# A change to a kernel

A Trainium2 kernel in Tile. Each change is traced through the code before it is run; then its result is given, and at the end why.

## The inputs

From the reference program:

~~~python
D_MODEL = 1024
BATCH = 1
SEQ = 256
DEPTH = 2
HEAD_DIM = 64
N_HEADS_A = 8
N_HEADS_B = 8
N_HEADS_C = 8
N_HEADS_D = 8
MOBA_BLOCK = 256
MOBA_TOPK = 3
MOBA_Q_CHUNK = 32
DILATED_BRANCHES = ((128, 1), (512, 4), (2048, 16))
Q_BLOCK = 128
MLA_Q_RANK = 256
MLA_KV_RANK = 256
MLA_NOPE_DIM = 64
MLA_ROPE_DIM = 32
MLA_V_DIM = 64
ROPE_THETA = 10000.0
REL_BUCKETS = 32
REL_MAX_DIST = 2048
D_FF = 2816
CONV_WIDTH = 3
NORM_EPS = 1e-6
N_EVEN = (DEPTH + 1) // 2
N_ODD = DEPTH // 2
AB_IN = 3 * HEAD_DIM * (N_HEADS_A + N_HEADS_B)
AB_OUT = HEAD_DIM * (N_HEADS_A + N_HEADS_B)
CD_IN = MLA_Q_RANK + MLA_KV_RANK + MLA_ROPE_DIM + 3 * HEAD_DIM * N_HEADS_D
CD_OUT = MLA_V_DIM * N_HEADS_C + HEAD_DIM * N_HEADS_D
kernel_name = 'hybrid_moba_dilated_mla_stickbreaking'
_drawn_inputs = setup_inputs
def setup_inputs(seed: int = 0) -> dict:
    key = jax.random.key(seed)
    ks = jax.random.split(key, 24)
    f32 = jnp.float32
    def dense(k, shape, fan_in, gain=1.0):
        return jax.random.normal(k, shape, f32) * (gain * fan_in ** -0.5)
    def gain(k, shape):
        return 1.0 + 0.05 * jax.random.normal(k, shape, f32)
    return {
        'x': jax.random.normal(ks[0], (BATCH, SEQ, D_MODEL), f32),
        'c': jax.random.normal(ks[1], (BATCH, D_MODEL), f32),
        'rel_bias': 0.5 * jax.random.normal(ks[2], (N_HEADS_A + N_HEADS_B, REL_BUCKETS), f32),
        'ada_w': dense(ks[3], (DEPTH, D_MODEL, 6 * D_MODEL), D_MODEL, 0.5),
        'ada_b': 0.02 * jax.random.normal(ks[4], (DEPTH, 6 * D_MODEL), f32),
        'mix_pre_g': gain(ks[5], (DEPTH, D_MODEL)),
        'mix_post_g': gain(ks[6], (DEPTH, D_MODEL)),
        'ffn_pre_g': gain(ks[7], (DEPTH, D_MODEL)),
        'ffn_post_g': gain(ks[8], (DEPTH, D_MODEL)),
        'ab_w_in': dense(ks[9], (N_EVEN, D_MODEL, AB_IN), D_MODEL),
        'ab_w_out': dense(ks[10], (N_EVEN, AB_OUT, D_MODEL), AB_OUT),
        'cd_w_in': dense(ks[11], (N_ODD, D_MODEL, CD_IN), D_MODEL),
        'mla_q_norm_g': gain(ks[12], (N_ODD, MLA_Q_RANK)),
        'mla_kv_norm_g': gain(ks[13], (N_ODD, MLA_KV_RANK)),
        'mla_w_uq': dense(ks[14], (N_ODD, MLA_Q_RANK, N_HEADS_C * (MLA_NOPE_DIM + MLA_ROPE_DIM)), MLA_Q_RANK),
        'mla_w_ukv': dense(ks[15], (N_ODD, MLA_KV_RANK, N_HEADS_C * (MLA_NOPE_DIM + MLA_V_DIM)), MLA_KV_RANK),
        'cd_w_out': dense(ks[16], (N_ODD, CD_OUT, D_MODEL), CD_OUT),
        'ffn_w_up': dense(ks[17], (DEPTH, D_MODEL, 2 * D_FF), D_MODEL),
        'ffn_conv_w': dense(ks[18], (DEPTH, CONV_WIDTH, 2 * D_FF), CONV_WIDTH),
        'ffn_conv_b': 0.02 * jax.random.normal(ks[19], (DEPTH, 2 * D_FF), f32),
        'ffn_w_down': dense(ks[20], (DEPTH, D_FF, D_MODEL), D_FF),
    }
def setup_inputs(seed=0):
    import zlib
    import numpy as np
    out = dict(_drawn_inputs(seed))
    spreads = {}
    factors = {'ffn_post_g': 2.912, 'mla_q_norm_g': 8.0, 'mla_kv_norm_g': 7.818, 'ffn_conv_b': 5.453}
    for name, (base, spread) in spreads.items():
        noise = np.random.default_rng([zlib.crc32(name.encode()), seed]).standard_normal(out[name].shape)
        drawn = base * np.exp(spread * noise) if base else spread * noise
        out[name] = jnp.asarray(drawn.astype(out[name].dtype))
    for name, factor in factors.items():
        out[name] = (out[name] * factor).astype(out[name].dtype)
    return out
~~~

## The kernel

This version passes the check below. Parts that the changes do not touch are left out, as marked.

~~~python
import math
from contextlib import ExitStack
import concourse.bass as bass
import concourse.tile as tile
from concourse import mybir
from concourse._compat import with_exitstack
from concourse.masks import make_identity
F32 = mybir.dt.float32
F32R = mybir.dt.float32r
BF16 = mybir.dt.bfloat16
AF = mybir.ActivationFunctionType
ALU = mybir.AluOpType
PSUM = bass.MemoryType.PSUM
DRAM = bass.MemoryType.DRAM
P = 128
S = 256
D = 1024
KT = D // P
DFF = 2816
NF = DFF // P
HD = 64
EPS = 1e-6
MASKED = -1e30
TW = 384
BUFS = {"raw": 4, "whi": 4, "wlo": 4, "aw": 2, "gate": 2, "qkv": 8, "s2": 24,
        "ss": 4, "rstd": 4, "st": 4, "rp": 2, "kr": 2}
@with_exitstack
def trunk_kernel(
    ctx: ExitStack,
    tc: tile.TileContext,
    x, c, rel_bias, ada_w, ada_b, mix_pre_g, mix_post_g, ffn_pre_g, ffn_post_g,
    ab_w_in, ab_w_out, cd_w_in, q_norm_g, kv_norm_g, w_uq, w_ukv, cd_w_out,
    ffn_w_up, ffn_conv_w, ffn_conv_b, ffn_w_down,
    k_onehot, k_reach, k_rope,
    out,
):
# ... lines 37 to 39 left out
    pool = lambda name, bufs, **kw: ctx.enter_context(tc.tile_pool(name=name, bufs=bufs, **kw))
    const = pool("const", 1)
    work = pool("work", 1)
    psy = pool("psy", 2, space=PSUM)
    psg = pool("psg", 4, space=PSUM)
    dram = pool("dram", 1, space=DRAM)
    def tl(tag, shape, name, dtype=F32):
        return work.tile(shape, dtype, tag=tag, name=name, bufs=BUFS[tag])
    def small(name, shape=(P, 512), dtype=F32):
        return tl("s2", list(shape), name, dtype)
    def bank(name):
        return psg.tile([P, 512], F32, tag="g", name=name)
    def y_tile(name):
        return psy.tile([P, 2, 512], F32, tag="y", name=name)
    def y_tiles(name):
        return [y_tile(f"{name}_{t}") for t in range(2)]
    ident = const.tile([P, P], F32, name="ident")
    make_identity(nc, ident)
    ones = const.tile([P, P], F32, name="ones")
    nc.gpsimd.memset(ones, 1.0)
    neg_half = const.tile([P, 1], F32, name="neg_half")
    nc.gpsimd.memset(neg_half, -0.5)
    vec_c = const.tile([8, P], F32, name="vec_c")
    nc.sync.dma_start(vec_c, c.rearrange("b (k p) -> (b k) p", p=P))
    def turned(src, n, name):
        ps = bank(f"ps_{name}")
        nc.tensor.transpose(ps[:, :n], src[:n, :], ident[:n, :n])
        dst = const.tile([P, n], F32, name=name)
        nc.vector.tensor_copy(dst, ps[:, :n])
        return dst
    nc.scalar.preload_act_table_set("natural_log_exp_and_others")
    cT = turned(vec_c, KT, "cT")
    sil = const.tile([P, KT], F32, name="sil")
    nc.scalar.activation(sil, cT, AF.Exp, scale=-1.0)
    nc.vector.tensor_scalar_add(sil, sil, 1.0)
    nc.vector.reciprocal(sil, sil)
    cpad = const.tile([P, KT, 32], F32, name="cpad")
    nc.gpsimd.memset(cpad, 0.0)
    nc.vector.tensor_mul(cpad[:, :, 0], sil, cT)
    mods = {}
    def ada_load(layer, c0, which=3):
        ws = []
        for u in [u for u in range(2) if which >> u & 1]:
            w = tl("aw", [P, 4, 512], f"aw_{layer}_{c0}_{u}")
            nc.sync.dma_start(
                w, ada_w[layer, u * 512:(u + 1) * 512, c0:c0 + 512].rearrange("(k p) f -> p k f", p=P))
            ws.append(w)
        return ws
    def ada_part(layer, c0, ws, brow=None):
        ps = bank(f"ada_{layer}_{c0}")
        for u in range(2):
            for j in range(4):
                nc.tensor.matmul(ps[32 * j:32 * j + 32, :], cpad[:, 4 * u + j, :], ws[u][:, j, :],
                                 start=(u == 0), stop=(u == 1), tile_position=(0, 32 * j))
        part = small(f"part_{layer}_{c0}")
        nc.scalar.copy(part, ps)
        if brow is not None:
            nc.vector.tensor_add(part[0:1, :], part[0:1, :], brow[0:1, :])
        return ps, part
    def ada_cols(layer, which, h, gain=None, ws=None):
        if h == 0:
            mods[layer, which] = const.tile([P, KT], F32, name=f"mod_{layer}_{which}")
        dst = mods[layer, which][:, 4 * h:4 * h + 4]
        c0 = which * D + h * 512
        ps, part = ada_part(layer, c0, ws or ada_load(layer, c0))
        for b in range(4):
            nc.tensor.transpose(ps[:, b * P:(b + 1) * P], part[:, b * P:(b + 1) * P], ident)
        nc.vector.tensor_reduce(dst, ps.rearrange("p (b j r) -> p b j r", j=4, r=32)[:, :, :, 0],
                                axis=mybir.AxisListType.X, op=ALU.add)
        b0 = layer * 48 + which * KT + 4 * h
        nc.vector.tensor_add(dst, dst, vT[:, b0:b0 + 4])
        if gain is not None:
            g0 = gain + layer * KT + 4 * h
            nc.vector.scalar_tensor_tensor(dst, dst, 1.0, vT[:, g0:g0 + 4], op0=ALU.add, op1=ALU.mult)
    def ada_gate(layer, which, h, post_g):
        if h == 0:
            mods[layer, which] = tl("gate", [P, D], f"gate_{layer}_{which}")
            nc.sync.dma_start(mods[layer, which], post_g[layer:layer + 1, :].broadcast_to([P, D]))
        g = mods[layer, which][:, h * 512:(h + 1) * 512]
        c0 = which * D + h * 512
        brow = small(f"brow_{layer}_{c0}")
        nc.scalar.dma_start(brow[0:1, :], ada_b[layer:layer + 1, c0:c0 + 512])
        ps, part = ada_part(layer, c0, ada_load(layer, c0), brow)
        nc.tensor.matmul(ps, ones, part, start=True, stop=True)
        nc.vector.tensor_mul(g, ps, g)
    MIX_G, FFN_G = 96, 112
    rest = []
    for layer in range(2):
        todo = [] if layer == 0 else [(lambda w=w, h=h, g=g: ada_cols(1, w, h, g))
                                      for w, g in ((1, MIX_G), (0, None)) for h in range(2)]
        todo += [(lambda l=layer, h=h: ada_gate(l, 2, h, mix_post_g)) for h in range(2)]
        todo += [(lambda l=layer, w=w, h=h, g=g: ada_cols(l, w, h, g))
                 for w, g in ((4, FFN_G), (3, None)) for h in range(2)]
        todo += [(lambda l=layer, h=h: ada_gate(l, 5, h, ffn_post_g)) for h in range(2)]
        rest += todo
    def more_ada(n=1):
        for _ in range(n):
            if rest:
                rest.pop(0)()
    def load(src, k, n, name):
        raw = tl("raw", [P, k, n], name)
        nc.sync.dma_start(raw, src.rearrange("(k p) f -> p k f", p=P))
        return raw
    def split(src, shape, name):
        hi = tl("whi", shape, f"{name}h", F32R)
        lo = tl("wlo", shape, f"{name}l", F32R)
        nc.scalar.copy(hi, src)
        nc.vector.tensor_sub(lo, src, hi.bitcast(F32))
        return hi, lo
    def mm3(ps, a, b, start, stop):
        (ah, al), (bh, bl) = a, b
        nc.tensor.matmul(ps, ah, bh, start=start, stop=False, skip_group_check=True)
        nc.tensor.matmul(ps, ah, bl, start=False, stop=False, skip_group_check=True)
        nc.tensor.matmul(ps, al, bh, start=False, stop=stop, skip_group_check=True)
    def rstd_of(ss, n, width, name):
        r = tl("rstd", [P, n], name)
        nc.vector.tensor_scalar(r, ss, 1.0 / width, EPS, op0=ALU.mult, op1=ALU.add)
        nc.gpsimd.tensor_tensor(r, r, neg_half.to_broadcast([P, n]), op=ALU.pow)
        return r
    def squares(src, ss, name):
        junk = small(f"junk{name}", src.shape, BF16)
        nc.scalar.activation(junk, src, AF.Square, accum_out=ss)
    hh = const.tile([P, KT, S], F32R, name="hh")
    hl = const.tile([P, KT, S], F32R, name="hl")
    def rstd_diag(ss, name):
        r = tl("rstd", [P, 1], f"r{name}")
        nc.vector.tensor_scalar(r, ss[:, 0:1], ss[:, 1:2], EPS * D, op0=ALU.add, op1=ALU.add)
        nc.gpsimd.tensor_tensor(r, r, neg_half, op=ALU.pow)
        dg = small(f"dg{name}", (P, P))
        nc.vector.tensor_scalar(dg, ident, r, D ** 0.5, op0=ALU.mult, op1=ALU.mult)
        return dg
    def turn(banks, t, ks, dg):
        for k in ks:
            nc.tensor.matmul(banks[k // 2][:, (k % 2) * S + t * P:(k % 2) * S + (t + 1) * P],
                             xr[:, t, k * P:(k + 1) * P], dg, start=True, stop=True)
    def h_part(xT, ks, toks, A, B, name):
        n = toks.stop - toks.start
        st = small(f"hs{name}", (P, len(ks), n))
        for i, k in enumerate(ks):
            src = xT[k // 2][:, (k % 2) * S + toks.start:(k % 2) * S + toks.stop]
            nc.vector.tensor_scalar(hh[:, k, toks], src, A[:, k:k + 1], B[:, k:k + 1], op0=ALU.mult, op1=ALU.add)
            nc.scalar.activation(st[:, i, :], src, AF.Identity, bias=B[:, k:k + 1], scale=A[:, k:k + 1])
        kk = slice(ks[0], ks[-1] + 1)
        nc.vector.tensor_sub(hl[:, kk, toks], st, hh[:, kk, toks].bitcast(F32))
    def x_squares(t, ss, half, name):
        squares(xr[:, t, half * 512:(half + 1) * 512], ss[:, half:half + 1], f"{name}_{t}_{half}")
    def boundary(ys, g, name, nxt=None):
        rs, sss, ygs = {}, {}, {}
        def take_y(t):
            ss = tl("ss", [P, 1], f"ssp{name}_{t}")
            squares(ys[t].rearrange("p a b -> p (a b)"), ss, f"p{name}_{t}")
            ygs[t] = [small(f"yg{name}_{t}_{half}") for half in range(2)]
            for half in range(2):
                nc.vector.tensor_mul(ygs[t][half], ys[t][:, half, :], g[:, half * 512:(half + 1) * 512])
            rs[t] = rstd_of(ss, 1, D, f"rp{name}_{t}")
        def add_y(t):
            sss[t] = tl("ss", [P, 2], f"ssn{name}_{t}")
            for half in range(2):
                xs = xr[:, t, half * 512:(half + 1) * 512]
                nc.vector.scalar_tensor_tensor(xs, ygs[t][half], rs[t], xs, op0=ALU.mult, op1=ALU.add)
                if nxt:
                    x_squares(t, sss[t], half, f"n{name}")
                else:
                    nc.sync.dma_start(out[0, t * P:(t + 1) * P, half * 512:(half + 1) * 512], xs)
# ... lines 204 to 206 left out
        if nxt:
            dgs = [rstd_diag(sss[t], f"n{name}_{t}") for t in range(2)]
            xT = [v[:, i, :] for v in y_tiles(f"xT{name}") for i in range(2)]
            for t in range(2):
                turn(xT, t, range(KT), dgs[t])
                for i in range(2):
                    h_part(xT, list(range(4 * i, 4 * i + 4)), slice(t * P, (t + 1) * P), *nxt, f"{name}_{t}_{i}")
    def feat_4(dst, wu, u, first):
        mms = [(w, h, k, f) for ws, h in ((wu, hh), (wu[:1], hl)) for k in range(4) for w in ws for f in range(2)]
        seen, left = set(), {f: 12 for f in range(2)}
        for w, h, k, f in mms:
            left[f] -= 1
            nc.tensor.matmul(dst(f), w[:, k, f * P:(f + 1) * P], h[:, 4 * u + k, :],
                             start=(u == 0 and first(f) and f not in seen), stop=(u == 1 and left[f] == 0),
                             skip_group_check=True)
            seen.add(f)
    def feat_mm(ps, raw, u, name, evac=None):
        for half in range(2):
            wu = split(raw[:, :, half * 256:(half + 1) * 256], [P, 4, 256], f"w{name}_{half}_{u}")
            feat_4(lambda f: ps[half][:, f * S:(f + 1) * S], wu, u, lambda f: f == 0)
            if evac:
                evac(half, ps[half])
    def tok_mm(ps, raw, u, n, name):
        for v in range(2):
            wu = split(raw[:, 2 * v:2 * v + 2, :], [P, 2, n], f"w{name}_{u}_{v}")
            for k in range(2):
                kk = 4 * u + 2 * v + k
                for t in range(2):
                    tt = (slice(None), kk, slice(t * P, (t + 1) * P))
                    mm3(ps[t], (hh[tt], hl[tt]), (wu[0][:, k, :], wu[1][:, k, :]),
                        start=(kk == 0), stop=(kk == KT - 1))
    def rows_of(w, u, c0, n, name):
        return load(w[u * 512:(u + 1) * 512, c0:c0 + n], 4, n, f"raw{name}_{u}")
    def qkv_tile(name):
        return tl("qkv", [P, 4, S], name)
    def keep_feat(dst, scale=None):
        def evac(half, ps):
            view = dst[:, 2 * half:2 * half + 2, :].rearrange("p a b -> p (a b)")
            if scale is not None:
                nc.scalar.mul(view, ps, scale)
            else:
                nc.vector.tensor_copy(view, ps)
        return evac
    def qkv_proj(w, c0, name, ada):
        q, k, v = (qkv_tile(f"{n}{name}") for n in "qkv")
        for i, (dst, sc) in enumerate(((q, HD ** -0.5), (k, None))):
            ps = y_tile(f"ps{name}_{i}")
            for u in range(2):
                feat_mm([ps[:, 0, :], ps[:, 1, :]], rows_of(w, u, c0 + i * 512, 512, f"{name}{i}"), u, f"{name}{i}",
                        keep_feat(dst, sc) if u else None)
            more_ada(ada)
        ps = y_tile(f"ps{name}_v")
        for u in range(2):
            tok_mm([ps[:, 0, :], ps[:, 1, :]], rows_of(w, u, c0 + 1024, 512, f"{name}v"), u, 512, f"{name}v")
        v = keep_v(v, [ps[:, 0, :], ps[:, 1, :]])
        more_ada(ada)
        return q, k, v
    def keep_v(v, ps):
        v = v.rearrange("p (t a) b -> p t (a b)", t=2)
        for t in range(2):
            (nc.scalar.copy if t else nc.vector.tensor_copy)(v[:, t, :], ps[t])
        return v
    class SoftmaxPair:
        def __init__(self, q, k, v, tables, name, row, in_y=False):
            self.q, self.k, self.v, self.tables, self.name, self.row = q, k, v, tables, name, row
            self.in_y = in_y
        def banks(self):
            if self.in_y:
                y = y_tile(f"s{self.name}")
                return [y[:, j, :] for j in range(2)]
            return [bank(f"s{self.name}_{j}") for j in range(2)]
        def scores(self):
            name = self.name
            self.ps = self.banks()
            for j in range(2):
                q, k, ps = self.q[j], self.k[j], self.ps[j]
                nc.tensor.matmul(ps[:, 0:P], q[:, 0:P], k[:, 0:P], start=True, stop=True)
                nc.tensor.matmul(ps[:, P:3 * P], q[:, P:S], k, start=True, stop=True)
            self.lt = [small(f"lt{name}_{j}", (P, 3 * P)) for j in range(2)]
            self.st = [tl("st", [P, 4], f"st{name}_{j}") for j in range(2)]
            for j in range(2):
                lt, st, tab = self.lt[j], self.st[j], self.tables[j]
                for t, cols, tt in ((0, slice(0, P), tab[:, P:S]), (1, slice(P, 3 * P), tab)):
                    nc.vector.tensor_tensor_reduce(out=lt[:, cols], in0=self.ps[j][:, cols], in1=tt, scale=-1.0,
                                                   scalar=3e38, op0=ALU.add, op1=ALU.min, accum_out=st[:, t:t + 1])
                    nc.scalar.activation(lt[:, cols], lt[:, cols], AF.Exp, bias=st[:, t:t + 1], scale=-1.0,
                                         accum_out=st[:, 2 + t:3 + t])
        def weights(self):
            for j in range(2):
                lt, st = self.lt[j], self.st[j]
                nc.vector.reciprocal(st[:, 2:4], st[:, 2:4])
                nc.vector.tensor_scalar_mul(lt[:, 0:P], lt[:, 0:P], st[:, 2:3])
                nc.vector.tensor_scalar_mul(lt[:, P:3 * P], lt[:, P:3 * P], st[:, 3:4])
                for b in range(3):
                    nc.tensor.transpose(self.ps[j][:, b * P:(b + 1) * P], lt[:, b * P:(b + 1) * P], ident)
            self.pts = [small(f"pts{self.name}_{j}", (P, 3 * P)) for j in range(2)]
            for j in range(2):
                (nc.scalar.copy if j else nc.vector.tensor_copy)(self.pts[j], self.ps[j][:, 0:3 * P])
        def values(self):
            v, o = self.v, self.ps[0]
            for j in range(2):
                nc.tensor.matmul(o[64 * j:64 * j + 64, 0:S], v[j][0], self.pts[j][:, 0:S],
                                 start=True, stop=False, skip_group_check=True)
            for j in range(2):
                nc.tensor.matmul(o[64 * j:64 * j + 64, P:S], v[j][1], self.pts[j][:, S:3 * P],
                                 start=False, stop=True, skip_group_check=True)
            return self.row, split_g(o[:, 0:S], f"oT{self.name}", self.row)
    class StickPair(SoftmaxPair):
        def scores(self):
            name = self.name
            self.ps = self.banks()
            for j in range(2):
                q, k, ps = self.q[j], self.k[j], self.ps[j]
                nc.tensor.matmul(ps[:, 0:S], k[:, 0:P], q, start=True, stop=False, skip_group_check=True)
                nc.tensor.matmul(ps[:, S:3 * P], k[:, P:S], q[:, P:S], start=False, stop=False,
                                 skip_group_check=True)
            self.lt = [small(f"sp{name}_{j}", (P, 3 * P)) for j in range(2)]
            m = [small(f"m{name}_{j}", (P, 3 * P)) for j in range(2)]
            for j in range(2):
                z, sp = self.ps[j][:, 0:3 * P], self.lt[j]
                nc.vector.tensor_scalar_max(m[j], z, 0.0)
                nc.vector.scalar_tensor_tensor(sp, m[j], -2.0, z, op0=ALU.mult, op1=ALU.add)
                nc.scalar.activation(sp, sp, AF.Exp)
                nc.scalar.activation(sp, sp, AF.Ln, bias=1.0)
                nc.vector.tensor_add(sp, sp, m[j])
                below(sp)
        def weights(self):
            for j in range(2):
                ps, sp = self.ps[j], self.lt[j]
                nc.tensor.matmul(ps[:, 0:S], neg_tri, sp[:, 0:S], start=False, stop=False, skip_group_check=True)
                nc.tensor.matmul(ps[:, S:3 * P], neg_tri, sp[:, S:3 * P], start=False, stop=False,
                                 skip_group_check=True)
                nc.tensor.matmul(ps[:, P:S], neg_ones, sp[:, S:3 * P], start=False, stop=True,
                                 skip_group_check=True)
            self.pts = [small(f"a{self.name}_{j}", (P, 3 * P)) for j in range(2)]
            for j in range(2):
                nc.scalar.activation(self.pts[j], self.ps[j][:, 0:3 * P], AF.Exp)
                below(self.pts[j])
    def attend(pairs, ada=()):
        gs = []
        for i in range(len(pairs) + 1):
            if i < len(pairs):
                pairs[i].scores()
            if i > 0:
                pairs[i - 1].weights()
                gs.append(pairs[i - 1].values())
                if i <= len(ada):
                    more_ada(ada[i - 1])
        return gs
    def below(t):
        for cols in (slice(0, P), slice(S, 3 * P)):
            nc.gpsimd.affine_select(t[:, cols], t[:, cols], pattern=[[1, P]], base=0, channel_multiplier=-1,
                                    compare_op=ALU.is_gt, fill=0.0)
    def head_rows(v, p):
        return [v[64 * j:64 * j + 64, p, :] for j in range(2)]
    def head_values(v, p):
        return [[v[:, t, (2 * p + j) * HD:(2 * p + j + 1) * HD] for t in range(2)] for j in range(2)]
    def split_g(src, name, n):
        g = small(name, (P, 2, S), F32R)
        (nc.scalar.copy if n % 2 else nc.vector.tensor_copy)(g[:, 0, :], src)
        nc.vector.tensor_sub(g[:, 1, :], src, g[:, 0, :].bitcast(F32))
        return g[:, 0, :], g[:, 1, :]
    def down(ys, g, wu, t, start, stop):
        tt = (slice(None), slice(t * P, (t + 1) * P))
        for h in range(2):
            hc = (slice(None), slice(h * 512, (h + 1) * 512))
            mm3(ys[t][:, h, :], (g[0][tt], g[1][tt]), (wu[0][hc], wu[1][hc]), start=start, stop=stop)
    def out_proj(ys, w, gs, first, last, name):
        tiles = []
        for i in range(0, len(gs), 2):
            raw = load(w[gs[i][0] * P:(gs[i][0] + 2) * P, :], 2, D, f"raw{name}_{i}")
            tiles += [(gs[i + n][1], split(raw[:, n, :], [P, D], f"w{name}_{i}_{n}")) for n in range(2)]
            if not (last and len(gs) == 4):
                for n in range(2):
                    for t in range(2):
                        down(ys, *tiles[i + n], t, first and i + n == 0, False)
        if last and len(gs) == 4:
            for t in range(2):
                for n, v in enumerate(tiles):
                    down(ys, *v, t, False, n == 3)
    def ffn(layer, ys, ada):
        w_up, w_down = ffn_w_up[layer], ffn_w_down[layer]
        def up(b):
# ... lines 390 to 401 left out
            for f in range(2):
                j = 2 * b + f
                tt = small(f"cv{name}_{f}", (P, 2, S))
                for s in range(2):
# ... lines 406 to 409 left out
                    nc.scalar.activation(tt[:, s, :], u_ps, AF.Identity, bias=cvT[:, bcol:bcol + 1], scale=col(2))
                    nc.vector.scalar_tensor_tensor(tt[:, s, 1:S], u_ps[:, 0:S - 1], col(1), tt[:, s, 1:S],
                                                   op0=ALU.mult, op1=ALU.add)
                    nc.vector.scalar_tensor_tensor(tt[:, s, 2:S], u_ps[:, 0:S - 2], col(0), tt[:, s, 2:S],
                                                   op0=ALU.mult, op1=ALU.add)
                nc.scalar.activation(tt[:, 0, :], tt[:, 0, :], AF.Gelu_apprx_tanh)
                nc.vector.tensor_mul(tt[:, 0, :], tt[:, 0, :], tt[:, 1, :])
                gs.append((j, split_g(tt[:, 0, :], f"g{name}_{f}", 1)))
            return gs
        nb = NF // 2
        gs = up(0)
        for b in range(1, nb):
            nxt = up(b)
            if b < nb - 1:
                out_proj(ys, w_down, gs, b == 1, False, f"d{layer}_{b}")
                if ada:
                    more_ada()
                    ada -= 1
                gs = nxt
        out_proj(ys, w_down, gs + nxt, False, True, f"d{layer}_{nb}")
    xr = const.tile([P, 2, D], F32, name="xr")
    first = ada_load(0, D, 1)
    vec_a = small("vec_a", (P, P))
    nc.sync.dma_start(vec_a[0:96, :], ada_b.rearrange("l (k p) -> (l k) p", p=P))
    nc.sync.dma_start(vec_a[96:112, :], mix_pre_g.rearrange("l (k p) -> (l k) p", p=P))
    nc.sync.dma_start(vec_a[112:128, :], ffn_pre_g.rearrange("l (k p) -> (l k) p", p=P))
    rb = small("rb", (16, 32))
    oh = small("oh", (32, TW))
    bias = small("bias", (16, TW))
    for dst, src in ((rb, rel_bias), (oh, k_onehot), (bias, k_reach)):
        nc.sync.dma_start(dst, src)
    vT = turned(vec_a, P, "vT")
    first += ada_load(0, D, 2)
    ada_cols(0, 1, 0, MIX_G, first)
    ps = bank("ps_rb")
    nc.tensor.transpose(ps[0:32, 0:16], rb, ident[0:16, 0:16])
    rbT = const.tile([32, 16], F32, name="rbT")
    nc.vector.tensor_copy(rbT, ps[0:32, 0:16])
    ps = bank("ps_bias")
    nc.tensor.matmul(ps[0:16, 0:TW], rbT, oh, start=True, stop=True)
    nc.vector.tensor_add(bias, ps[0:16, 0:TW], bias)
    for t in range(2):
        nc.sync.dma_start(xr[:, t, :], x[0, t * P:(t + 1) * P, :])
    ada_cols(0, 0, 0)
    A, B = mods[0, 1], mods[0, 0]
    dgs = []
    for t in range(2):
        ss = tl("ss", [P, 2], f"ssm0_{t}")
        for half in range(2):
            x_squares(t, ss, half, "m0")
        dgs.append(rstd_diag(ss, f"m0_{t}"))
    w_in = ab_w_in[0]
    raw_q, raw_k = (rows_of(w_in, 0, i * 512, 512, f"a{i}") for i in range(2))
    def half_of_h(half):
        banks = {i: bank(f"xTm0_{i}") for i in (2 * half, 2 * half + 1)}
        for t in range(2):
            turn(banks, t, range(4 * half, 4 * half + 4), dgs[t])
        for i in (2 * half, 2 * half + 1):
            h_part(banks, [2 * i, 2 * i + 1], slice(0, S), A, B, f"m0_{i}")
    half_of_h(0)
    cvT = const.tile([P, 352], F32, name="cvT")
    cw = ffn_conv_w.rearrange("l j (k p) -> (l j k) p", p=P)
    for i in range(3):
        n = min(P, 352 - i * P)
        v = small(f"vec_b{i}", (P, P))
        if i < 2:
            nc.sync.dma_start(v, cw[i * P:(i + 1) * P, :])
        else:
            nc.sync.dma_start(v[0:8, :], cw[256:264, :])
            nc.sync.dma_start(v[8:96, :], ffn_conv_b.rearrange("l (k p) -> (l k) p", p=P))
        ps = bank(f"ps_cv{i}")
        nc.tensor.transpose(ps[:, :n], v[:n, :], ident[:n, :n])
        nc.vector.tensor_copy(cvT[:, i * P:i * P + n], ps[:, :n])
    aws = [ada_load(0, w * D + 512) for w in (1, 0)]
    qkv = tuple(qkv_tile(f"{n}a") for n in "qkv")
    pq, pk = y_tile("psa_q"), y_tile("psa_k")
    feat_mm([pq[:, 0, :], pq[:, 1, :]], raw_q, 0, "aq")
    ada_cols(0, 1, 1, MIX_G, aws[0])
    raw_v = rows_of(w_in, 0, 1024, 512, "av")
    feat_mm([pk[:, 0, :], pk[:, 1, :]], raw_k, 0, "ak")
    ada_cols(0, 0, 1, None, aws[1])
    half_of_h(1)
    pv = [bank(f"psa_v{t}") for t in range(2)]
    tok_mm(pv, raw_v, 0, 512, "av")
    bias_d = dram.tile([16, 32, TW], F32, name="bias_d")
    nc.sync.dma_start(bias_d, bias[:, None, :].to_broadcast([16, 32, TW]))
    feat_mm([pq[:, 0, :], pq[:, 1, :]], rows_of(w_in, 1, 0, 512, "aq"), 1, "aq", keep_feat(qkv[0], HD ** -0.5))
    feat_mm([pk[:, 0, :], pk[:, 1, :]], rows_of(w_in, 1, 512, 512, "ak"), 1, "ak", keep_feat(qkv[1]))
    tok_mm(pv, rows_of(w_in, 1, 1024, 512, "av"), 1, 512, "av")
    qkv = (qkv[0], qkv[1], keep_v(qkv[2], pv))
    in_order.close()
    def bias_tables(h0):
        t = qkv_tile(f"bt{h0}")
        for i in range(4):
            nc.sync.dma_start(t[32 * i:32 * i + 32], bass.AP(
                tensor=bias_d.tensor, offset=bias_d.offset + h0 * 32 * TW + P - 1 - 32 * i,
                ap=[[TW - 1, 32], [32 * TW, 4], [1, S]]))
        return t
    def pairs_ab(group, q, k, v):
        tabs = [bias_tables(group * 8 + 4 * i) for i in range(2)]
        return [SoftmaxPair(head_rows(q, p), head_rows(k, p), head_values(v, p),
                            [tabs[p // 2][:, 2 * (p % 2) + j, :] for j in range(2)],
                            f"ab{group}_{p}", group * 4 + p, group == 1 and p % 2 == 1) for p in range(4)]
    gs = attend(pairs_ab(0, *qkv), (0, 1, 0, 0))
    qkv = qkv_proj(w_in, 1536, "b", 0)
    gs += attend(pairs_ab(1, *qkv), (0, 0, 0, 5))
    ys = y_tiles("y0m")
    out_proj(ys, ab_w_out[0], gs[0:4], True, False, "o0a")
    gs = gs[4:]
    out_proj(ys, ab_w_out[0], gs, False, True, "o0c")
    boundary(ys, mods[0, 2], "m0", (mods[0, 4], mods[0, 3]))
    more_ada(2)
    ys = y_tiles("y0f")
    ffn(0, ys, 4)
    neg_ones = const.tile([P, P], F32, name="neg_ones")
    nc.gpsimd.memset(neg_ones, -1.0)
    neg_tri = const.tile([P, P], F32, name="neg_tri")
    nc.gpsimd.affine_select(neg_tri, neg_ones, pattern=[[-1, P]], base=0, channel_multiplier=1,
                            compare_op=ALU.is_ge, fill=0.0)
    causal = const.tile([P, S], F32, name="causal")
    nc.gpsimd.memset(causal, 0.0)
    nc.gpsimd.affine_select(causal, causal, pattern=[[-1, S]], base=P, channel_multiplier=1,
                            compare_op=ALU.is_ge, fill=MASKED)
    rope = const.tile([P, 2, 4, 16], F32, name="rope")
    nc.sync.dma_start(rope, k_rope)
    vec_l = small("vec_l", (4, P))
    nc.scalar.dma_start(vec_l[0:2, :], q_norm_g.rearrange("b (k p) -> (b k) p", p=P))
    nc.scalar.dma_start(vec_l[2:4, :], kv_norm_g.rearrange("b (k p) -> (b k) p", p=P))
    lg = turned(vec_l, 4, "lg")
    boundary(ys, mods[0, 5], "f0", (mods[1, 1], mods[1, 0]))
    more_ada(2)
    nc.scalar.preload_act_table_set("natural_log_exp_and_others")
    w_in = cd_w_in[0]
    cps = y_tiles("c")
    for half in range(2):
        for u in range(2):
            tok_mm([cps[t][:, half, 0:272] for t in range(2)],
                   rows_of(w_in, u, half * 272, 272, f"c{half}"), u, 272, f"c{half}")
    cn, krs = [], []
    for t in range(2):
        ct = small(f"ct{t}")
        kr = tl("kr", [P, 1, 32], f"krr{t}")
        cp = nc.scalar.copy if t else nc.vector.tensor_copy
        cp(ct[:, 0:272], cps[t][:, 0, 0:272])
        cp(ct[:, 272:512], cps[t][:, 1, 0:240])
        cp(kr[:, 0, :], cps[t][:, 1, 240:272])
        ss = tl("ss", [P, 2], f"ssc{t}")
        junk = small(f"junkc{t}", (P, 2, 256))
        for i in range(2):
            nc.scalar.activation(junk[:, i, :], ct[:, i * 256:(i + 1) * 256], AF.Square, accum_out=ss[:, i:i + 1])
        r = rstd_of(ss, 2, 256, f"rc{t}")
        for i in range(2):
# ... lines 562 to 566 left out
        ps = bank(f"pct{i}")
# ... lines 568 to 578 left out
    def latent(w, i, n, name):
        outs = y_tiles(name)
        raw = load(w, 2, n, f"raw{name}")
        for kk in range(2):
            wu = split(raw[:, kk, :], [P, n], f"w{name}{kk}")
            for t in range(2):
                tt = (slice(None), kk, slice(t * P, (t + 1) * P))
                for hf in range(2):
                    hc = (slice(None), slice(hf * (n // 2), (hf + 1) * (n // 2)))
                    mm3(outs[t][:, hf, 0:n // 2], (chl[i][0][tt], chl[i][1][tt]), (wu[0][hc], wu[1][hc]),
                        start=(kk == 0), stop=(kk == 1))
        return outs
    def roped(dst, src, cos, sin, nh, name):
        tmp = tl("rp", [P, 4, nh, 16], f"rp{name}")
        cb, sb = (v[:, None, :].to_broadcast([P, nh, 16]) for v in (cos, sin))
        nc.vector.tensor_mul(tmp[:, 0], src[:, :, 0:16], cb)
        nc.vector.tensor_mul(tmp[:, 1], src[:, :, 16:32], sb)
        nc.vector.tensor_mul(tmp[:, 2], src[:, :, 0:16], sb)
        nc.vector.tensor_mul(tmp[:, 3], src[:, :, 16:32], cb)
        nc.gpsimd.tensor_tensor(dst[:, :, 0:16], tmp[:, 0], tmp[:, 1], op=ALU.subtract)
        nc.gpsimd.tensor_tensor(dst[:, :, 16:32], tmp[:, 2], tmp[:, 3], op=ALU.add)
    def to_T(src, dst, t, i, name):
        ps = bank(f"pT{name}_{i}")
        for n in range(4):
            nc.tensor.transpose(ps[0:96, n * P:(n + 1) * P], src[:, n, :], ident)
        (nc.scalar.copy if i else nc.vector.tensor_copy)(
            dst[i][0:96, :, t * P:(t + 1) * P], ps[0:96, :].rearrange("p (h s) -> p h s", h=4))
# ... lines 606 to 629 left out
    def pair_c(p):
        hs = (2 * p, 2 * p + 1)
        return SoftmaxPair([mq[n // 4][0:96, n % 4, :] for n in hs], [mk[n // 4][0:96, n % 4, :] for n in hs],
                           head_values(mv, p), [causal, causal], f"c{p}", p, p % 2 == 1)
    def pair_d(p):
        return StickPair(head_rows(dq, p), head_rows(dk, p), head_values(dv, p), None, f"d{p}", 4 + p, p % 2 == 1)
# ... lines 636 to 661 left out
    rope = np.stack([cos * sc, sin * sc, cos, sin], axis=1).astype(f)
    rope = np.ascontiguousarray(rope.reshape(2, P, 4, 16).transpose(1, 0, 2, 3))
    return {"k_onehot": onehot, "k_reach": reach, "k_rope": rope}
_INS = ['x', 'c', 'rel_bias', 'ada_w', 'ada_b', 'mix_pre_g', 'mix_post_g', 'ffn_pre_g', 'ffn_post_g',
        'ab_w_in', 'ab_w_out', 'cd_w_in', 'mla_q_norm_g', 'mla_kv_norm_g', 'mla_w_uq', 'mla_w_ukv', 'cd_w_out',
        'ffn_w_up', 'ffn_conv_w', 'ffn_conv_b', 'ffn_w_down']
def kernel(**inputs):
# ... lines 669 to 674 left out
    for name, a in given:
        arrays[f"in_{name}"] = a
        args.append(nc.dram_tensor(f"in_{name}", a.shape, mybir.dt.from_np(a.dtype), kind="ExternalInput").ap())
    args.append(nc.dram_tensor("out_0", (1, S, D), F32, kind="ExternalOutput").ap())
# ... lines 679 to 683 left out
~~~

## The check

Each version is built for the chip and then run in the instruction-level simulator with its race detector on. The run must end, and the outputs must be finite and agree with the reference within bounds. A version can fail by a data race, a semaphore race, a deadlock, NaN or inf, wrong values, a read of memory that it has not written, or a refusal by the build. The simulator fills memory that was never written with NaN and refuses most reads of bytes that still belong to an earlier tile. Tile gives a tile its slot at its first write; tiles of one tag take their slots in the order in which the code first writes them, while other ready work may be reordered; a deadlock over slots is found when the kernel is built. The race detector takes semaphore waits and drains, with what follows from them, as order. Queue order serves between TensorE's matmuls and transposes, except in the row-tile case below; on another engine it does not order a compute instruction's write after an earlier compute instruction's read, whatever the distance. It also counts as data races, when nothing orders them, two engines on one PSUM bank and 32-partition quadrant, reads included; two matmuls from different row tiles of one tiling mode into one bank and quadrant; and two Pool instructions in which different Q7 cores both read or both write the same 16 partitions, the cores being counted from each operand's start partition. A wait on an engine's compute instruction covers its earlier compute instructions. Most reads of SBUF or PSUM bytes last written under another tensor's name are refused, padding included.

## Change 1, to the kernel above

~~~diff
--- before.py
+++ after.py
@@ -22,7 +22,7 @@
 EPS = 1e-6
 MASKED = -1e30
 TW = 384
-BUFS = {"raw": 4, "whi": 4, "wlo": 4, "aw": 2, "gate": 2, "qkv": 8, "s2": 24,
+BUFS = {"raw": 4, "whi": 4, "wlo": 4, "aw": 2, "gate": 2, "qkv": 8, "t": 13, "o": 8, "part": 2, "brow": 1,
         "ss": 4, "rstd": 4, "st": 4, "rp": 2, "kr": 2}
 @with_exitstack
 def trunk_kernel(
@@ -40,17 +40,16 @@
     pool = lambda name, bufs, **kw: ctx.enter_context(tc.tile_pool(name=name, bufs=bufs, **kw))
     const = pool("const", 1)
     work = pool("work", 1)
-    psy = pool("psy", 2, space=PSUM)
-    psg = pool("psg", 4, space=PSUM)
+    psum = pool("psum", 1, space=PSUM)
     dram = pool("dram", 1, space=DRAM)
     def tl(tag, shape, name, dtype=F32):
         return work.tile(shape, dtype, tag=tag, name=name, bufs=BUFS[tag])
-    def small(name, shape=(P, 512), dtype=F32):
-        return tl("s2", list(shape), name, dtype)
-    def bank(name):
-        return psg.tile([P, 512], F32, tag="g", name=name)
+    def small(name, shape=(P, 512), dtype=F32, tag="t"):
+        return tl(tag, list(shape), name, dtype)
+    def bank(name, tag="g"):
+        return psum.tile([P, 512], F32, tag=tag, name=name, bufs={"g": 3, "a": 1}[tag])
     def y_tile(name):
-        return psy.tile([P, 2, 512], F32, tag="y", name=name)
+        return psum.tile([P, 2, 512], F32, tag="y", name=name, bufs=2)
     def y_tiles(name):
         return [y_tile(f"{name}_{t}") for t in range(2)]
     ident = const.tile([P, P], F32, name="ident")
@@ -62,7 +61,7 @@
     vec_c = const.tile([8, P], F32, name="vec_c")
     nc.sync.dma_start(vec_c, c.rearrange("b (k p) -> (b k) p", p=P))
     def turned(src, n, name):
-        ps = bank(f"ps_{name}")
+        ps = bank(f"ps_{name}", "a")
         nc.tensor.transpose(ps[:, :n], src[:n, :], ident[:n, :n])
         dst = const.tile([P, n], F32, name=name)
         nc.vector.tensor_copy(dst, ps[:, :n])
@@ -76,22 +75,22 @@
     cpad = const.tile([P, KT, 32], F32, name="cpad")
     nc.gpsimd.memset(cpad, 0.0)
     nc.vector.tensor_mul(cpad[:, :, 0], sil, cT)
-    mods = {}
-    def ada_load(layer, c0, which=3):
+    mods, last_load = {}, []
+    def ada_load(layer, c0, which=(0, 1), tag="aw"):
         ws = []
-        for u in [u for u in range(2) if which >> u & 1]:
-            w = tl("aw", [P, 4, 512], f"aw_{layer}_{c0}_{u}")
-            nc.sync.dma_start(
-                w, ada_w[layer, u * 512:(u + 1) * 512, c0:c0 + 512].rearrange("(k p) f -> p k f", p=P))
+        for u in which:
+            w = tl(tag, [P, 4, 512], f"aw_{layer}_{c0}_{u}")
+            last_load[:] = [nc.sync.dma_start(
+                w, ada_w[layer, u * 512:(u + 1) * 512, c0:c0 + 512].rearrange("(k p) f -> p k f", p=P))]
             ws.append(w)
         return ws
     def ada_part(layer, c0, ws, brow=None):
-        ps = bank(f"ada_{layer}_{c0}")
+        ps = bank(f"ada_{layer}_{c0}", "a")
         for u in range(2):
             for j in range(4):
                 nc.tensor.matmul(ps[32 * j:32 * j + 32, :], cpad[:, 4 * u + j, :], ws[u][:, j, :],
                                  start=(u == 0), stop=(u == 1), tile_position=(0, 32 * j))
-        part = small(f"part_{layer}_{c0}")
+        part = small(f"part_{layer}_{c0}", tag="part")
         nc.scalar.copy(part, ps)
         if brow is not None:
             nc.vector.tensor_add(part[0:1, :], part[0:1, :], brow[0:1, :])
@@ -112,14 +111,16 @@
             g0 = gain + layer * KT + 4 * h
             nc.vector.scalar_tensor_tensor(dst, dst, 1.0, vT[:, g0:g0 + 4], op0=ALU.add, op1=ALU.mult)
     def ada_gate(layer, which, h, post_g):
+        c0 = which * D + h * 512
+        ws = ada_load(layer, c0)
         if h == 0:
             mods[layer, which] = tl("gate", [P, D], f"gate_{layer}_{which}")
-            nc.sync.dma_start(mods[layer, which], post_g[layer:layer + 1, :].broadcast_to([P, D]))
+            with tc.issue_after(last_load[0].ins):
+                nc.sync.dma_start(mods[layer, which], post_g[layer:layer + 1, :].broadcast_to([P, D]))
         g = mods[layer, which][:, h * 512:(h + 1) * 512]
-        c0 = which * D + h * 512
-        brow = small(f"brow_{layer}_{c0}")
+        brow = small(f"brow_{layer}_{c0}", tag="brow")
         nc.scalar.dma_start(brow[0:1, :], ada_b[layer:layer + 1, c0:c0 + 512])
-        ps, part = ada_part(layer, c0, ada_load(layer, c0), brow)
+        ps, part = ada_part(layer, c0, ws, brow)
         nc.tensor.matmul(ps, ones, part, start=True, stop=True)
         nc.vector.tensor_mul(g, ps, g)
     MIX_G, FFN_G = 96, 112
@@ -362,7 +363,7 @@
     def head_values(v, p):
         return [[v[:, t, (2 * p + j) * HD:(2 * p + j + 1) * HD] for t in range(2)] for j in range(2)]
     def split_g(src, name, n):
-        g = small(name, (P, 2, S), F32R)
+        g = small(name, (P, 2, S), F32R, tag="o")
         (nc.scalar.copy if n % 2 else nc.vector.tensor_copy)(g[:, 0, :], src)
         nc.vector.tensor_sub(g[:, 1, :], src, g[:, 0, :].bitcast(F32))
         return g[:, 0, :], g[:, 1, :]
@@ -428,36 +429,36 @@
                 gs = nxt
         out_proj(ys, w_down, gs + nxt, False, True, f"d{layer}_{nb}")
     xr = const.tile([P, 2, D], F32, name="xr")
-    first = ada_load(0, D, 1)
-    vec_a = small("vec_a", (P, P))
+    first = ada_load(0, D, (0,))
+    vec_a = small("vec_a", (P, P), tag="o")
     nc.sync.dma_start(vec_a[0:96, :], ada_b.rearrange("l (k p) -> (l k) p", p=P))
     nc.sync.dma_start(vec_a[96:112, :], mix_pre_g.rearrange("l (k p) -> (l k) p", p=P))
     nc.sync.dma_start(vec_a[112:128, :], ffn_pre_g.rearrange("l (k p) -> (l k) p", p=P))
-    rb = small("rb", (16, 32))
-    oh = small("oh", (32, TW))
-    bias = small("bias", (16, TW))
+    rb = small("rb", (16, 32), tag="o")
+    oh = small("oh", (32, TW), tag="o")
+    bias = small("bias", (16, TW), tag="o")
     for dst, src in ((rb, rel_bias), (oh, k_onehot), (bias, k_reach)):
         nc.sync.dma_start(dst, src)
     vT = turned(vec_a, P, "vT")
-    first += ada_load(0, D, 2)
+    first += ada_load(0, D, (1,))
     ada_cols(0, 1, 0, MIX_G, first)
-    ps = bank("ps_rb")
+    ps = bank("ps_rb", "a")
     nc.tensor.transpose(ps[0:32, 0:16], rb, ident[0:16, 0:16])
     rbT = const.tile([32, 16], F32, name="rbT")
     nc.vector.tensor_copy(rbT, ps[0:32, 0:16])
-    ps = bank("ps_bias")
+    ps = bank("ps_bias", "a")
     nc.tensor.matmul(ps[0:16, 0:TW], rbT, oh, start=True, stop=True)
     nc.vector.tensor_add(bias, ps[0:16, 0:TW], bias)
     for t in range(2):
         nc.sync.dma_start(xr[:, t, :], x[0, t * P:(t + 1) * P, :])
-    ada_cols(0, 0, 0)
-    A, B = mods[0, 1], mods[0, 0]
     dgs = []
     for t in range(2):
         ss = tl("ss", [P, 2], f"ssm0_{t}")
         for half in range(2):
             x_squares(t, ss, half, "m0")
         dgs.append(rstd_diag(ss, f"m0_{t}"))
+    ada_cols(0, 0, 0, None, ada_load(0, 0, tag="raw"))
+    A, B = mods[0, 1], mods[0, 0]
     w_in = ab_w_in[0]
     raw_q, raw_k = (rows_of(w_in, 0, i * 512, 512, f"a{i}") for i in range(2))
     def half_of_h(half):
@@ -467,36 +468,36 @@
         for i in (2 * half, 2 * half + 1):
             h_part(banks, [2 * i, 2 * i + 1], slice(0, S), A, B, f"m0_{i}")
     half_of_h(0)
-    cvT = const.tile([P, 352], F32, name="cvT")
-    cw = ffn_conv_w.rearrange("l j (k p) -> (l j k) p", p=P)
-    for i in range(3):
-        n = min(P, 352 - i * P)
-        v = small(f"vec_b{i}", (P, P))
-        if i < 2:
-            nc.sync.dma_start(v, cw[i * P:(i + 1) * P, :])
-        else:
-            nc.sync.dma_start(v[0:8, :], cw[256:264, :])
-            nc.sync.dma_start(v[8:96, :], ffn_conv_b.rearrange("l (k p) -> (l k) p", p=P))
-        ps = bank(f"ps_cv{i}")
-        nc.tensor.transpose(ps[:, :n], v[:n, :], ident[:n, :n])
-        nc.vector.tensor_copy(cvT[:, i * P:i * P + n], ps[:, :n])
-    aws = [ada_load(0, w * D + 512) for w in (1, 0)]
+    aws = [ada_load(0, D + 512), ada_load(0, 512, tag="raw")]
+    raw_v = rows_of(w_in, 0, 1024, 512, "av")
     qkv = tuple(qkv_tile(f"{n}a") for n in "qkv")
     pq, pk = y_tile("psa_q"), y_tile("psa_k")
+    pv = [bank(f"psa_v{t}") for t in range(2)]
+    ada_cols(0, 1, 1, MIX_G, aws[0])
     feat_mm([pq[:, 0, :], pq[:, 1, :]], raw_q, 0, "aq")
-    ada_cols(0, 1, 1, MIX_G, aws[0])
-    raw_v = rows_of(w_in, 0, 1024, 512, "av")
+    ada_cols(0, 0, 1, None, aws[1])
     feat_mm([pk[:, 0, :], pk[:, 1, :]], raw_k, 0, "ak")
-    ada_cols(0, 0, 1, None, aws[1])
+    tok_mm(pv, raw_v, 0, 512, "av")
     half_of_h(1)
-    pv = [bank(f"psa_v{t}") for t in range(2)]
-    tok_mm(pv, raw_v, 0, 512, "av")
     bias_d = dram.tile([16, 32, TW], F32, name="bias_d")
     nc.sync.dma_start(bias_d, bias[:, None, :].to_broadcast([16, 32, TW]))
     feat_mm([pq[:, 0, :], pq[:, 1, :]], rows_of(w_in, 1, 0, 512, "aq"), 1, "aq", keep_feat(qkv[0], HD ** -0.5))
     feat_mm([pk[:, 0, :], pk[:, 1, :]], rows_of(w_in, 1, 512, 512, "ak"), 1, "ak", keep_feat(qkv[1]))
     tok_mm(pv, rows_of(w_in, 1, 1024, 512, "av"), 1, 512, "av")
     qkv = (qkv[0], qkv[1], keep_v(qkv[2], pv))
+    cvT = const.tile([P, 352], F32, name="cvT")
+    cw = ffn_conv_w.rearrange("l j (k p) -> (l j k) p", p=P)
+    for i in range(3):
+        n = min(P, 352 - i * P)
+        v = small(f"vec_b{i}", (P, P), tag="o")
+        if i < 2:
+            nc.sync.dma_start(v, cw[i * P:(i + 1) * P, :])
+        else:
+            nc.sync.dma_start(v[0:8, :], cw[256:264, :])
+            nc.sync.dma_start(v[8:96, :], ffn_conv_b.rearrange("l (k p) -> (l k) p", p=P))
+        ps = bank(f"ps_cv{i}", "a")
+        nc.tensor.transpose(ps[:, :n], v[:n, :], ident[:n, :n])
+        nc.vector.tensor_copy(cvT[:, i * P:i * P + n], ps[:, :n])
     in_order.close()
     def bias_tables(h0):
         t = qkv_tile(f"bt{h0}")
@@ -530,9 +531,7 @@
     nc.gpsimd.memset(causal, 0.0)
     nc.gpsimd.affine_select(causal, causal, pattern=[[-1, S]], base=P, channel_multiplier=1,
                             compare_op=ALU.is_ge, fill=MASKED)
-    rope = const.tile([P, 2, 4, 16], F32, name="rope")
-    nc.sync.dma_start(rope, k_rope)
-    vec_l = small("vec_l", (4, P))
+    vec_l = small("vec_l", (4, P), tag="o")
     nc.scalar.dma_start(vec_l[0:2, :], q_norm_g.rearrange("b (k p) -> (b k) p", p=P))
     nc.scalar.dma_start(vec_l[2:4, :], kv_norm_g.rearrange("b (k p) -> (b k) p", p=P))
     lg = turned(vec_l, 4, "lg")
@@ -540,6 +539,9 @@
     more_ada(2)
     nc.scalar.preload_act_table_set("natural_log_exp_and_others")
     w_in = cd_w_in[0]
+    rope = const.tile([P, 2, 4, 16], F32, name="rope")
+    with tc.issue_after(last_load[0].ins):
+        nc.sync.dma_start(rope, k_rope)
     cps = y_tiles("c")
     for half in range(2):
         for u in range(2):
~~~

### Trace

1. Diff, hunk by hunk.
 - `BUFS`: tag `s2` (24) becomes `t` 13, `o` 8, `part` 2, `brow` 1.
 - Pools: `psy`/`psg` become one `psum` pool with `g` 3 banks, `a` 1 bank, `y` 2 tiles of 2 banks.
 - `turned`: its bank moves to `a`.
 - `ada_load`: takes a tuple and a tag, and records `last_load`. `ada_part` uses bank `a` and tag `part`.
 - `ada_gate`: weight loads come first, the gate DMA is put behind them, `brow` gets its own tag.
 - `split_g`: tag `o`.
 - Prologue: `vec_a`, `rb`, `oh`, `bias` go to `o`; `ps_rb`, `ps_bias` to `a`; `ada_cols(0, 0, 0)` goes after the squares, with weights in `raw`.
 - First projections: `aws[1]` in `raw`, `raw_v` earlier, `tok_mm(pv, raw_v, ...)` before `half_of_h(1)`, the `cvT` block to the end.
 - `vec_l` to `o`; `rope` and its DMA later, behind `last_load`.

2. Space. The `work` slots were 24 of `s2` and are 13 + 8 + 2 + 1 = 24, each at most 2 KiB per partition ([P, 512] fp32, or the bf16 `junk` of 1024 elements). No growth. PSUM: 3 + 1 + 2·2 = 8 banks, exactly the 8 that the Trainium skill's PSUM page gives per partition. It fits with nothing spare.

3. Are the moved names written before they are read? `cvT` is now filled before `in_order.close()`, and its printed reader is in `ffn`, called later. `rope` is written by its DMA ahead of the rope code that follows `cps`. `A, B = mods[0, 1], mods[0, 0]` still precedes `half_of_h(0)`. `vT` is made before `ada_cols(0, 1, 0, ...)`. All closed by program order with tracked dependencies.

4. Bank `a`, one slot. In `ada_cols` the bank `ps` is written by matmuls, copied to `part`, overwritten by transposes, then read by `tensor_reduce`, which frees it. `ada_gate` ends with `nc.vector.tensor_mul(g, ps, g)`. `turned`, `ps_rb`, `ps_bias` and `ps_cv{i}` each end with one vector read. No two such tiles are open together in code order, so one slot serves.

5. Issue order of the gate DMA. `with tc.issue_after(last_load[0].ins)` puts a sync DMA after the second weight load, also on sync. The load needs an `aw` slot, released by earlier `ada_part` matmuls, which need no later gate. Could the edge close a cycle? The two `aw` slots are freed by work preceding this gate, so it does not. For `rope`, `last_load` is the load of an earlier `more_ada`, again earlier work.

6. Tag `raw`, 4 slots. First writes: two halves of `ada_load(0, 0, tag="raw")`, `raw_q`, `raw_k` fill all four. The halves of `aws[1]` take the first two after `ada_cols(0, 0, 0, ...)`. `raw_v` is the seventh and takes `raw_q`'s slot once `feat_mm(... raw_q, 0 ...)` has split it. That `feat_mm` is written after `raw_v`'s load; the load is a sync DMA and the split is scalar and vector work, so a per-engine order lets it go ahead. The `in_order` context is opened in omitted lines (37 to 39), so what it enforces stays unsettled.

7. Tag `g` in the prologue. `half_of_h(0)` takes 2 of 3 banks and frees them. `tok_mm(pv, raw_v, 0, ...)` then takes 2 for `psa_v0`, `psa_v1`, held until `keep_v`, which follows `tok_mm` for u = 1, which needs `hh` columns 4 to 7 from `half_of_h(1)`. That call uses `xTm0_2` and `xTm0_3`, with one bank left. In code order t = 0 writes k = 4, 5 into `xTm0_2`, then k = 6, 7 into `xTm0_3`, before t = 1 writes `xTm0_2`. With reordering, t = 1's k = 4, 5 can go first, `h_part` for i = 2 reads and frees the bank, and `xTm0_3` follows; the `t` tiles `hsm0_2`, then `hsm0_3` keep their order. Under a strict order it would hang here. Undecided because `in_order` is not printed.

8. Tag `g` in the first attention, after `in_order.close()`, so reordering is allowed. `pairs_ab(0, ...)` passes `group == 1 and p % 2 == 1`, which is False for all four pairs, so each takes 2 banks of `g`. `attend` runs `pairs[0].scores()`, then at i = 1 `pairs[1].scores()`, then `pairs[0].weights()` and `.values()`.
 Slots: pair 0 takes g0, g1; pair 1's `ps[0]` takes g2; pair 1's `ps[1]` needs a fourth, which the old `psg` with 4 had and the new tag with 3 does not.

9. Can reordering free a bank? Pair 0's `ps[1]` is last read by `self.pts[j]` copying `self.ps[j][:, 0:3 * P]` for j = 1. Pair 0's `ps[0]` is kept even longer, as `o` in `values()`, whose matmuls read both `pts` tiles. So either release needs `ptsab0_0_1`, a tile of tag `t`, to be first written.
 First writes in tag `t`, code order: `ltab0_0_0`, `ltab0_0_1`, `ltab0_1_0`, `ltab0_1_1`, `ptsab0_0_0`, `ptsab0_0_1`.
 `ltab0_1_1` is first written by `tensor_tensor_reduce` with `in0=self.ps[j][:, cols]`, j = 1, thus after pair 1's `ps[1]` has been written, which has no bank.

10. The cycle: pair 1's `ps[1]` waits for pair 0 to give up a bank; that waits for `ptsab0_0_1`; that stands in tag `t` behind `ltab0_1_1`; that reads pair 1's `ps[1]`. Tiles of one tag are first written in code order, so spare `t` slots (13, few in use) do not help: this is order, not space. Could `pts` be under another tag? `small(f"pts{self.name}_{j}", (P, 3 * P))` keeps the default `tag="t"`, and `lt` likewise. Could pair 1 sit in `y`? Only for group 1. Nothing in the diff opens the cycle.

11. Other places. Group 1 alternates `g` and `y`: pair 2's `g` scores come after pair 0's `values()`, so 3 banks suffice there. Tag `o`: the prologue uses 4 slots and then 3 for `vec_b`, all freed; `attend` over both groups leaves 8 `oT` tiles, exactly 8, freed by `out_proj`. The omitted tail of the CD layer is not judged.

12. Weighing. No data race or uninitialised read was found in the printed changes. The prologue squeeze of step 7 may stop the build sooner if `in_order` is strict, and that would be the same kind of failure. The slot cycle of steps 8 to 10 is certain under the stated first-write order, on every schedule. The forecast is a deadlock over slots, found when the kernel is built.

Verdict before the run: it deadlocks (chance of passing: 7 in 100).

### Result

The version deadlocked.

~~~text
DeadlockException: Deadlock detected!
Tile sab0_1_1_631 (needed by I-634, InstMatmult from kernel.py::284) is waiting for a slot of tag 'g' of pool 'psum' (bufs=3); all of that tag's slots are held by sab0_0_0_612, sab0_0_1_613, sab0_1_0_630.
Tile bt8_1110 (needed by I-1111, InstDMACopy from kernel.py::505) is waiting for a slot of tag 'qkv' of pool 'work' (bufs=8); all of that tag's slots are held by bt0_602, bt4_607, ka_219, kb_799, qa_218, qb_798, va_220, vb_800.
Tile wo0c_0_0h_1462 (needed by I-1464, InstTensorCopy from kernel.py::147) is waiting for a slot of tag 'whi' of pool 'work' (bufs=4); all of that tag's slots are held by wo0a_0_0h_1394, wo0a_0_1h_1398, wo0a_2_0h_1428, wo0a_2_1h_1432.
Tile rawu0_1_0_1820 (needed by I-1821, InstDMACopy from kernel.py::397) is waiting for a slot of tag 'raw' of pool 'work' (bufs=4); all of that tag's slots are held by rawo0c_0_1460, rawo0c_2_1470, rawu0_0_0_1676, rawu0_0_1_1735.
Tile brow_1_2560_3864 (needed by I-3865, InstDMACopy from kernel.py::122) is waiting for a slot of tag 'brow' of pool 'work' (bufs=1); all of that tag's slots are held by brow_1_2048_3844.
Tile gate_1_2_3842 (needed by I-3843, InstDMACopy from kernel.py::119) is waiting for a slot of tag 'gate' of pool 'work' (bufs=2); all of that tag's slots are held by gate_0_2_716, gate_0_5_1634.
Tile aw_1_2560_0_3860 (needed by I-3861, InstDMACopy from kernel.py::83) is waiting for a slot of tag 'aw' of pool 'work' (bufs=2); all of that tag's slots are held by aw_1_2048_0_3838, aw_1_2048_1_3840.
If the tiles on a line above must be live at the same time, raise bufs= for their tag or give some of them another tag.
  line 681, in kernel: with tile.TileContext(nc, schedule_with_timeline_sim=True) as tc:
~~~

## Trying a fix

Steps 8 to 10 found it: `sab0_1_1` lacks a `g` bank while `sab0_0_0`, `sab0_0_1` and `sab0_1_0` hold all 3. Group 0 must never need two open pairs in `g`; PSUM has no spare bank, so odd pairs go to `y`, as in group 1.

~~~diff
--- before.py
+++ after.py
@@ -511,5 +511,5 @@
         return [SoftmaxPair(head_rows(q, p), head_rows(k, p), head_values(v, p),
                             [tabs[p // 2][:, 2 * (p % 2) + j, :] for j in range(2)],
-                            f"ab{group}_{p}", group * 4 + p, group == 1 and p % 2 == 1) for p in range(4)]
+                            f"ab{group}_{p}", group * 4 + p, p % 2 == 1) for p in range(4)]
     gs = attend(pairs_ab(0, *qkv), (0, 1, 0, 0))
     qkv = qkv_proj(w_in, 1536, "b", 0)
~~~

Pair 1 now opens in `y`, whose tiles `pq` and `pk` are evacuated by `keep_feat`. Pair 2 needs `g` only after pair 0's `values()`, so 3 banks serve. The `y` order becomes `sab0_1`, `sab0_3`, then the group 1 projection, each freed by earlier work, and PSUM stays at 8 banks. The remaining risk is a second slot shortage in the left-out tail, with `g` at 3 or `t` at 13. Chance of passing: 80 in 100.

The patched version passed the check.

The run confirms the cure: with odd pairs of group 0 in `y`, 3 `g` banks suffice; it was not run on a chip. The cause's "must never need two open pairs in `g`" is too strong: 2 + 1 banks fit if the second head's scores follow `values()` of the earlier pair. Group 1's projection now queues for `y` behind `sab0_1` and `sab0_3`. The forecast's doubt about the left-out tail did not materialise.

## Why change 1 failed

The deciding rule is the check's: tiles of one tag are first written in the order in which the code writes them, so spare `t` slots cannot let `pts` pass an earlier `lt`. Before the change the fourth bank of `psg` protected `attend`, which writes `pairs[i].scores()` before `pairs[i - 1].weights()`. The message shows the wait for a bank; the half in `t` is inferred from the code.

On a chip. The build stops while the instructions are being ordered, so no program exists and nothing reaches a chip.

The trace in hindsight. Steps 8 to 10 decided it and hold: the 2 + 2 count against three `g` slots, then the first-write order in tag `t`.

The doubts of steps 6 and 7, which rested on the unprinted `in_order`, are settled: the prologue did not stop the build, and the patched version, which leaves those lines alone, passes. Step 11's group 1 count also ran there, with group 0 alternating between `g` and `y` in the same way. The CD layer, which rested on left-out lines, passed with it.

To carry over. When a change lowers the slots of a tag, count the tiles the code holds open at once, in a software-pipelined loop across two iterations. If the count exceeds the slots, check whether the work that frees one waits for the missing slot, directly or because a tile it writes is queued, in its own tag, behind a tile whose first write waits for that slot.
